# A change to a kernel

A Trainium2 kernel in raw Bass. Each change is traced through the code before it is run; then its result is given, and at the end why.

## The inputs

From the reference program:

~~~python
D_MODEL = 1024
BATCH = 1
SEQ = 1024
DEPTH = 1
DEC_BATCH = 8
DEC_SEQ = 1
PAST_LEN = 512
PAGE_SIZE = 128
R_HEADS = 4
R_DK = 128
R_DV = 256
R_CHUNK = 128
R_ROT_BASE = 10000.0
A_HEADS = 4
A_DQ = 64
A_DV = 2 * A_DQ
A_QBLOCK = 128
ROPE_THETA = 500000.0
ROT_DIM = A_DQ // 4
R_QK_W = R_HEADS * R_DK
R_V_W = R_HEADS * R_DV
A_QK_W = A_HEADS * 2 * A_DQ
A_V_W = A_HEADS * A_DV
_IN_SIZES = (R_QK_W, R_QK_W, R_V_W, A_QK_W, A_QK_W, A_V_W, D_MODEL, D_MODEL)
IN_COLS = sum(_IN_SIZES)
IN_SPLITS = tuple(int(s) for s in np.cumsum(_IN_SIZES)[:-1])
P_HEADS = 8
P_NKEYS = 128
P_NEXPERTS = P_NKEYS * P_NKEYS
P_DKEY = 256
P_TOPK = 16
P_TOKBLOCK = 128
NORM_EPS = 1e-6
SUBLN_EPS = 1e-5
kernel_name = 'retention_diffattn_peer_hybrid_step'
_drawn_inputs = setup_inputs
def setup_inputs(seed: int = 0) -> dict:
    key = jax.random.key(seed)
    ks = jax.random.split(key, 24)
    f32 = jnp.float32
    n_pages = PAST_LEN // PAGE_SIZE
    n_pool = (DEC_BATCH * n_pages * 5) // 4
    def nrm(k, shape, scale):
        return jax.random.normal(k, shape, f32) * scale
    def gain(k, shape):
        return 1.0 + 0.01 * jax.random.normal(k, shape, f32)
    page_table = jax.random.permutation(ks[5], n_pool)[:DEC_BATCH * n_pages].reshape(DEC_BATCH, n_pages).astype(jnp.int32)
    return {
        'x_prompt': nrm(ks[0], (BATCH, SEQ, D_MODEL), 1.0),
        'x_sample': nrm(ks[1], (DEC_BATCH, DEC_SEQ, D_MODEL), 1.0),
        'state_ret': nrm(ks[2], (DEPTH, DEC_BATCH, R_HEADS, R_DK, R_DV), 0.5),
        'cache_k': nrm(ks[3], (DEPTH, n_pool, PAGE_SIZE, A_HEADS, 2 * A_DQ), 1.0),
        'cache_v': nrm(ks[4], (DEPTH, n_pool, PAGE_SIZE, A_HEADS, A_DV), 1.0),
        'page_table': page_table,
        'g_mix': gain(ks[6], (DEPTH, D_MODEL)),
        'w_in': nrm(ks[7], (DEPTH, D_MODEL, IN_COLS), D_MODEL ** -0.5),
        'lam_q1': nrm(ks[8], (DEPTH, A_DQ), 0.1),
        'lam_k1': nrm(ks[9], (DEPTH, A_DQ), 0.1),
        'lam_q2': nrm(ks[10], (DEPTH, A_DQ), 0.1),
        'lam_k2': nrm(ks[11], (DEPTH, A_DQ), 0.1),
        'g_subln': gain(ks[12], (DEPTH, A_DV)),
        'w_br_ret': nrm(ks[13], (DEPTH, R_V_W, D_MODEL), R_V_W ** -0.5),
        'w_br_att': nrm(ks[14], (DEPTH, A_V_W, D_MODEL), A_V_W ** -0.5),
        'w_out': nrm(ks[15], (DEPTH, D_MODEL, D_MODEL), D_MODEL ** -0.5),
        'g_ffn': gain(ks[16], (DEPTH, D_MODEL)),
        'w_query': nrm(ks[17], (DEPTH, D_MODEL, P_HEADS * P_DKEY), D_MODEL ** -0.5),
        'sub_keys': nrm(ks[18], (DEPTH, P_HEADS, 2, P_NKEYS, P_DKEY // 2), (P_DKEY // 2) ** -0.5),
        'expert_u': nrm(ks[19], (DEPTH, P_NEXPERTS, D_MODEL), D_MODEL ** -0.5),
        'expert_v': nrm(ks[20], (DEPTH, P_NEXPERTS, D_MODEL), 0.5),
        'g_final': gain(ks[21], (D_MODEL,)),
    }
def setup_inputs(seed=0):
    import zlib
    import numpy as np
    out = dict(_drawn_inputs(seed))
    spreads = {}
    factors = {'lam_k1': 3.374, 'lam_q2': 3.456, 'g_subln': 65.031, 'g_final': 161.74, 'g_ffn': 18.113}
    for name, (base, spread) in spreads.items():
        noise = np.random.default_rng([zlib.crc32(name.encode()), seed]).standard_normal(out[name].shape)
        drawn = base * np.exp(spread * noise) if base else spread * noise
        out[name] = __import__('jax').numpy.asarray(drawn.astype(out[name].dtype))
    for name, factor in factors.items():
        out[name] = (out[name] * factor).astype(out[name].dtype)
    return out
~~~

## The kernel

This version passes the check below. Parts that the changes do not touch are left out, as marked.

~~~python
from contextlib import ExitStack
import numpy as np
import concourse.bass as bass
from concourse import mybir
from concourse.alu_op_type import AluOpType as ALU
F32 = mybir.dt.float32
F32R = mybir.dt.float32r
U32 = mybir.dt.uint32
I32 = mybir.dt.int32
ACT = mybir.ActivationFunctionType
AX_X = mybir.AxisListType.X
ds = bass.ds
P = 128
D = 1024
KD = D // P
SEQ = 1024
NS = 8
T = SEQ + NS
NT = SEQ // P
BANK = 512
RH, RDK, RDV = 4, 128, 256
AH, ADQ, ADV = 4, 64, 128
ROT = ADQ // 4
PAST, PAGE = 512, 128
NPAGE = PAST // PAGE
POOL = 40
PH, NK, TOPK = 8, 128, 16
WR = 2 * RH * RDK + RH * RDV
WA = 2 * AH * 2 * ADQ + AH * ADV
# ... lines 30 to 36 stand in the diff
UB = 5
WB = 3
FIRST, LT = 2, 5
DT = NT - LT
LOOK, DENSE = LT * P, DT * P
NKS = P // NS
GATES, EXPERTS, FINAL = range(24, 27)
class Chain:
    def __init__(self, eng, sem, base=0):
        self.eng, self.sem, self.base, self.n = eng, sem, base, 0
# ... lines 47 to 50 left out
class Numbers:
    KEPT, STAGES = 52, (48, 48)
    def __init__(self, nc):
        self.nc, first = nc, min(nc.free_semaphores)
        self.all = range(first, first + self.KEPT + sum(self.STAGES))
# ... lines 56 to 60 left out
    def keep(self, name):
        return self.nc.alloc_semaphore(name, next(self.kept))
# ... lines 63 to 70 left out
class Scope(ExitStack):
# ... lines 72 to 75 left out
    def sem(self, name):
        return self.enter_context(self.nc.semaphore(name, next(self.mine)))
    def block(self, last=False):
        return self.enter_context(self.nc.Block(no_gpsimd_drain=not last))
class Memory:
# ... lines 81 to 83 left out
    def place(self, name, shape, first, last=None, dt=F32, top=False):
        last = first if last is None else last
# ... lines 86 to 90 left out
        for lo, hi in taken:
# ... lines 92 to 95 left out
        lo = -at - size if top else at
        self.placed.append((lo, lo + size, first, last))
        self.last = lo
# ... lines 99 to 104 left out
class Ahead:
# ... lines 106 to 112 left out
    def load_ret(self, sp, part, b):
        cols = slice(b * BANK, (b + 1) * BANK)
        sp.dma_start(part.w_ret[b][:, :, :], self.a["w_ret"][:, :, cols]).then_inc(self.ret[b], 16)
    def load_att(self, sp, part, b):
        cols = slice(b * BANK, (b + 1) * BANK)
# ... lines 118 to 133 left out
        self.lo, self.width = tiles[0][1], sum(r for _, _, r in tiles)
# ... lines 135 to 142 left out
    def columns(self, buf, t, rows=P):
        lo = t * P - self.lo
        return buf[:, :, lo:lo + rows]
class Lookup:
    BATCH = 2
    SLOTS = 7
    def __init__(self, nc, a, mem, numbers, h_dram, z_dram, sum_dram, first):
        self.nc, self.a, self.h_dram, self.z_dram, self.sum_dram = nc, a, h_dram, z_dram, sum_dram
# ... lines 151 to 155 left out
        self.z, self.sums = keep("z2_rows", [P, 2, D], first), keep("sums", [P, 2, D], first)
        self.slot = keep("rows", [P, self.SLOTS, 2 * D], first)
        self.landed = [numbers.keep(f"lk_landed{s}") for s in range(self.SLOTS)]
        self.z_in, self.h_in, self.stored = ([numbers.keep(f"lk_{n}{u}") for u in range(2)] for n in (
            "z2_rows_loaded", "h_rows_loaded", "sums_stored"))
        self.dotted, self.gelu_done, self.weighed, self.added = (
            numbers.keep("lk_" + n) for n in ("dotted", "gelu_done", "weighed", "added"))
        self.steps = [(t, k) for t in range(LT) for k in range(PICKS)] + [(LT, k) for k in range(PH)]
        self.batches = len(self.steps) // self.BATCH
# ... lines 165 to 167 left out
    def open_tile(self, pool, t):
        u = t % 2
        if t >= 2:
            pool.wait_ge(self.dotted, PICKS * (t - 1))
        if t < LT:
            pool.dma_start(self.z[:, u, :], self.z_dram[t * P:(t + 1) * P, :]).then_inc(self.z_in[u], 16)
            if t >= 2:
                pool.wait_ge(self.stored[u], 16 * (t // 2))
            pool.dma_start(self.sums[:, u, :], self.h_dram[t * P:(t + 1) * P, :]).then_inc(self.h_in[u], 16)
        else:
            for s in range(NS):
                pool.dma_start(self.z[s * NKS:(s + 1) * NKS, u, :],
                               self.z_dram[SEQ + s, :].partition_broadcast(NKS)).then_inc(self.z_in[u], 16)
    def store_tile(self, pool, t):
        pool.wait_ge(self.added, PICKS * (t + 1))
        pool.dma_start(self.sum_dram[t * P:(t + 1) * P, :], self.sums[:, t % 2, :]).then_inc(self.stored[t % 2], 16)
    def gather(self, pool, n):
        t, k = self.steps[n]
        s = n % self.SLOTS
        if k == 0:
            self.open_tile(pool, t)
# ... lines 189 to 195 stand in the diff
    def dot(self, dve, n):
        t, k = self.steps[n]
        s = n % self.SLOTS
        if k == 0:
            dve.wait_ge(self.z_in[t % 2], 16 * (t // 2 + 1) if t < LT else 16 * (t // 2 + NS))
        dve.wait_ge(self.landed[s], 16 * (n // self.SLOTS + 1))
        u = self.slot[:, s, 0:D]
        self.nc.vector.scalar_tensor_tensor(
            out=u, in0=u, scalar=1.0, in1=self.z[:, t % 2, :], op0=ALU.mult, op1=ALU.mult,
            accum_out=self.w[:, t % 2, k:k + 1]).then_inc(self.dotted, 1)
    def weigh(self, act, b):
        t, k = self.steps[self.BATCH * b]
        act.wait_ge(self.dotted, self.BATCH * (b + 1))
        cols = slice(k, k + self.BATCH)
        self.nc.scalar.activation(self.w[:, t % 2, cols], self.w[:, t % 2, cols],
                                  ACT.Gelu).then_inc(self.gelu_done, 1)
        act.wait_ge(self.gelu_done, b + 1)
        gate = self.gates[:, t, :, :].rearrange("p h k -> p (h k)") if t < LT else self.gates_s
        for c in range(k, k + self.BATCH):
            last = self.nc.scalar.activation(self.w[:, t % 2, c:c + 1], self.w[:, t % 2, c:c + 1], ACT.Copy,
                                             scale=gate[:, c:c + 1])
        last.then_inc(self.weighed, 1)
    def add(self, dve, n):
        t, k = self.steps[n]
        v = self.slot[:, n % self.SLOTS, D:2 * D]
        total = self.sums[:, t % 2, :]
        w = self.w[:, t % 2, k:k + 1]
        dve.wait_ge(self.weighed, n // self.BATCH + 1)
        if k == 0 and t < LT:
            dve.wait_ge(self.h_in[t % 2], 16 * (t // 2 + 1))
        elif k == 0:
            dve.wait_ge(self.stored[t % 2], 16 * (t // 2))
        if k == 0 and t == LT:
            self.nc.vector.tensor_scalar(total, v, w, None, ALU.mult).then_inc(self.added, 1)
        else:
            dve.wait_ge(self.added, n)
            self.nc.vector.scalar_tensor_tensor(out=total, in0=v, scalar=w, in1=total, op0=ALU.mult,
                                                op1=ALU.add).then_inc(self.added, 1)
# ... lines 234 to 256 left out
def build(nc, a, stop=99):
    with ExitStack() as top:
        mem, numbers = Memory(nc), Numbers(nc)
# ... lines 260 to 262 left out
        h_dram, z_dram = dram("h_scratch", [T, D]), dram("z2_row_scratch", [T, D])
        sum_dram, g_dram = dram("row_sum_scratch", [LOOK, D]), dram("gate_scratch", [NK, P, DENSE])
        gs_dram, is_dram = dram("sample_gate_scratch", [PH * NS, NKS]), dram("sample_index_scratch", [PH * NS, NKS], U32)
        ps = top.enter_context(nc.psum_tensor("ps", [P, 8, BANK], F32))
        A, B, C = parts = [Part(0, TILES[:FIRST]), Part(1, TILES[FIRST:LT]), Part(2, TILES[LT:])]
        ident = mem.place("ident", [P, P], A.norm, FINAL)
        lam = mem.place("lam", [P, 1], A.norm, FINAL)
        state = mem.place("ret_state", [P, RH, RDV], A.ret, C.ret)
        look = Lookup(nc, a, mem, numbers, h_dram, z_dram, sum_dram, B.norm)
# ... lines 272 to 275 left out
        C.z = mem.place("zT_C", [P, KD, C.width], B.route, EXPERTS)
        for p in parts:
            p.w_ret, p.w_att = [], []
            for b in range(WR // BANK):
                begin = p.norm if p is A else p.norm - (b < p.banks_early)
# ... lines 281 to 283 left out
        for p in parts:
# ... lines 285 to 293 left out
            p.a = mem.place(f"aT_{p.name}", [P, AH, p.width], p.att, p.merge)
            p.w_query = mem.place(f"w_query_{p.name}", [P, WB, KD, P], p.res, p.route)
            p.w_out = [mem.place(f"w_out_{p.name}{b}", [P, KD, BANK], p.merge, p.res) for b in range(2)]
        ahead = Ahead(a, numbers)
        ahead.U = mem.place("ex_u", [P, UB, KD, P], GATES, EXPERTS)
        picks = [mem.place(n, [P, DENSE], C.route, GATES) for n in ("gT", "iT", "jT")]
        for p in parts:
            lookup = look if p is not A else None
            if p is A:
                norm_phase(nc, a, ps, ident, mem, p, lam, ahead)
            retention_phase(nc, a, ps, ident, mem, p, state, rows_s, ahead, lookup)
            attention_projection(nc, a, ps, ident, mem, p, kT_dram, rows_s, ahead, lookup)
            attention_phase(nc, a, ps, ident, mem, p, lam, ahead if p is not C else None, lookup)
            if p is C:
                sample_phase(nc, a, ps, ident, mem, p, rows_s, lam)
            merge_phase(nc, a, ps, mem, p, ahead, p is C, lookup)
            residual_phase(nc, a, ps, ident, mem, p, ahead, h_dram, z_dram, lookup)
            following = None if p is C else parts[p.index + 1]
# ... lines 312 to 320 stand in the diff
        def sb(n, shape):
            return mem.place(f"mix{half.name}_{n}", shape, half.norm)
        def sem(n):
            return ctx.sem(f"mix{half.name}_{n}")
        gain = sb("gain", [P, KD])
        x, z, junk, st = sb("x", [P, 2, D]), sb("z", [P, 2, D]), sb("junk", [P, D]), sb("st", [P, 2, 4])
        s_const, s_step, s_sum, s_exp = sem("consts_loaded"), sem("lam_step"), sem("lam_sums"), sem("lam_exps")
        lv, lp, le = sb("lam_vectors", [P, 4, ADQ]), sb("lam_products", [P, 2, ADQ]), sb("lam_parts", [P, 4])
        n = 16 * 3
        loaded, squared, mean, root, inverse, scaled, turned, kept = ([sem(f"{x_}{u}") for u in range(2)] for x_ in (
# ... lines 331 to 333 left out
        block = ctx.block()
        @block.sync
        def _(sp):
            for i, u, it, t, lo, rows in tiles:
                if it:
                    sp.wait_ge(scaled[u], it)
                sp.dma_start(x[0:rows, u, :], a["x"][lo:lo + rows, :]).then_inc(loaded[u], 16)
                if i == 1:
                    sp.dma_start(gain[:, :], a["g_mix"]).then_inc(s_const, 16)
                    sp.dma_start(ident[:, :], a["ident"]).then_inc(s_const, 16)
                    sp.dma_start(lv[:, :, :], a["lams"].partition_broadcast(P)).then_inc(s_const, 16)
            for b in range(WR // BANK):
                ahead.load_ret(sp, half, b)
            sp.wait_ge(s_exp, 3)
        @block.scalar
        def _(act):
            for i, u, it, t, lo, rows in tiles:
                act.wait_ge(loaded[u], 16 * it + 16)
                nc.scalar.activation(junk[0:rows, :], x[0:rows, u, :], ACT.Square,
                                     accum_out=st[0:rows, u, 0:1]).then_inc(squared[u], 1)
                act.wait_ge(mean[u], it + 1)
                nc.scalar.activation(st[0:rows, u, 2:3], st[0:rows, u, 1:2], ACT.Sqrt).then_inc(root[u], 1)
            act.wait_ge(s_sum, 1)
            nc.scalar.activation(le[:, 2:4], le[:, 0:2], ACT.Exp).then_inc(s_exp, 1)
        @block.vector
        def _(dve):
            link = Chain(dve, s_step)
            for i, u, it, t, lo, rows in tiles:
                dve.wait_ge(squared[u], it + 1)
                nc.vector.tensor_scalar(st[0:rows, u, 1:2], st[0:rows, u, 0:1], 1.0 / D, EPS,
                                        ALU.mult, ALU.add).then_inc(mean[u], 1)
                dve.wait_ge(root[u], it + 1)
                nc.vector.reciprocal(st[0:rows, u, 3:4], st[0:rows, u, 2:3]).then_inc(inverse[u], 1)
                dve.wait_ge(inverse[u], it + 1)
                if it:
                    dve.wait_ge(turned[u], it)
# ... lines 370 to 381 left out
        def _(pool):
            pool.wait_ge(s_exp, 1)
            nc.gpsimd.tensor_tensor(le[:, 0:1], le[:, 2:3], le[:, 3:4], ALU.subtract).then_inc(s_exp, 1)
            pool.wait_ge(s_exp, 2)
            nc.gpsimd.tensor_scalar(lam[:, :], le[:, 0:1], LAM_INIT, None, ALU.add).then_inc(s_exp, 1)
        @block.tensor
        def _(pe):
            pe.wait_ge(s_const, n)
            for i, u, it, t, lo, rows in tiles:
                pe.wait_ge(scaled[u], it + 1)
                if it:
                    pe.wait_ge(kept[u], it)
                for c in range(KD):
                    last = nc.tensor.transpose(ps[:, 2 * u + c // 4, (c % 4) * P:(c % 4) * P + rows],
                                               z[0:rows, u, c * P:(c + 1) * P], ident[0:rows, 0:rows])
                last.then_inc(turned[u], 1)
def retention_phase(nc, a, ps, ident, mem, half, state, rows_s, ahead, look):
# ... lines 399 to 401 left out
    with Scope(nc) as ctx:
        def sb(n, shape, dt=F32):
            return mem.place(f"ret{half.name}_{n}", shape, half.ret, dt=dt)
        def sem(n):
            return ctx.sem(f"ret{half.name}_{n}")
# ... lines 407 to 416 left out
        junk = sb("junk", [P, RDV])
        st = sb("st", [P, 4, RH])
        s_tab = sem("tables_loaded")
        state_zero, inv, sq_step = sem("state_zero"), sem("inverse"), sem("square_step")
# ... lines 421 to 426 left out
        squares, mean, root, normed = sem("squares"), sem("mean"), sem("root"), sem("normed_ready")
        turned, kept, stored = sem("out_turned"), sem("out_kept"), sem("stored")
# ... lines 429 to 432 left out
        block = ctx.block()
# ... lines 434 to 455 left out
        def _(pool):
            if T0 == 0:
                nc.gpsimd.memset(state[:, :, :], 0.0).then_inc(state_zero, 1)
            if look:
                look.on_pool(pool, HEAD + 3 * M - 1 + TAIL)
# ... lines 461 to 638 left out
def attention_projection(nc, a, ps, ident, mem, half, kT_dram, rows_s, ahead, look):
# ... lines 640 to 644 left out
    with Scope(nc) as ctx:
        def sb(n, shape, dt=F32):
            return mem.place(f"ap{half.name}_{n}", shape, half.proj, dt=dt)
        def sem(n):
            return ctx.sem(f"ap{half.name}_{n}")
        cosa, sina = sb("cos", [P, M + 1, 8]), sb("sin", [P, M + 1, 8])
        NG = 4 * AH
# ... lines 652 to 658 left out
        prods, v_kept, turned, kept = sem("products"), sem("v_kept"), sem("qk_turned"), sem("qk_kept")
        k_stored, v_stored = sem("k_rows_stored"), sem("v_rows_stored")
        block = ctx.block()
# ... lines 662 to 691 left out
        def _(pool):
            if look:
                look.on_pool(pool, HOSTED * M + TAIL)
# ... lines 695 to 774 left out
def attention_phase(nc, a, ps, ident, mem, half, lam, ahead, look):
    KT, VA = half.KT, half.VA
    with Scope(nc) as ctx:
        def sb(n, shape, dt=F32):
            return mem.place(f"at{half.name}_{n}", shape, half.att, dt=dt)
        def sem(n):
            return ctx.sem(f"at{half.name}_{n}")
# ... lines 782 to 785 left out
        sm = sb("sums", [P, 2, 4])
        first, M = half.whole[0][0], len(half.whole)
        o, sq = sb("out", [P, M, AH, ADV]), sb("squares", [P, AH, ADV])
        st = sb("st", [P, 4, M, AH])
        gain = sb("gain", [P, 1])
# ... lines 791 to 793 left out
        turned, kept, summed = sem("weights_turned"), sem("weights_kept"), sem("values_summed")
        chain, squares = sem("chain"), sem("squares")
        out_kept, mean, root = sem("out_kept"), sem("mean"), sem("root")
        normed, out_turned, out_stored = sem("normed"), sem("out_turned"), sem("out_columns_kept")
        SC = float(ADQ) ** -0.5
        steps = [(first + m, h) for m in range(M) for h in range(AH)]
        N = len(steps)
        def score_ps(c, nk):
            return ps[:, 2 * c:2 * c + 2, :].rearrange("p b n -> p (b n)")[:, 0:nk]
        block = ctx.block()
        @block.sync
        def _(sp):
            sp.dma_start(mask[:, :], a["att_mask"]).then_inc(s_tab, 16)
            sp.dma_start(gain[:, :], a["g_subln"]).then_inc(s_tab, 16)
            if ahead:
                for k in range(2):
                    ahead.load_merge(sp, half, k)
        @block.gpsimd
        def _(pool):
            if look:
                look.on_pool(pool, N)
# ... lines 815 to 836 left out
            def values(s):
                t, h = steps[s]
                pe.wait_ge(kept, s + 1)
                m = t - first
                if h == 0 and m >= 2:
                    pe.wait_ge(out_kept, m - 1)
                for b in range(t + 1):
                    last = nc.tensor.matmul(ps[:, 6 + m % 2, h * P:(h + 1) * P], wT[:, s % 2, b * P:(b + 1) * P],
                                            VA[:, b, h * ADV:(h + 1) * ADV], start=(b == 0), stop=(b == t))
                last.then_inc(summed, 1)
# ... lines 847 to 960 left out
def sample_phase(nc, a, ps, ident, mem, half, rows_s, lam):
    J = NS * RH
    R = 2 * J
    with Scope(nc) as ctx:
        def sb(n, shape, dt=F32):
            return mem.place("sa_" + n, shape, half.sample, dt=dt)
        def sem(n):
            return ctx.sem("sa_" + n)
# ... lines 969 to 976 left out
        junk = sb("junk", [J, RDV])
        st = sb("st", [R, 8])
# ... lines 979 to 990 left out
        gain = sb("gain", [P, 1])
        pt = sb("page_table", [1, NS * NPAGE], I32)
        s_tab, s_pt = sem("tables_loaded"), sem("page_table_loaded")
        s_state, state_used, stored = ([sem(f"state_{n}{u}") for u in range(2)] for n in ("loaded", "used", "stored"))
        k_in = [sem(f"key_pages{u}") for u in range(2)]
        v_in = [sem(f"value_pages{u}") for u in range(2)]
# ... lines 997 to 1001 left out
        maxed, exped, p_turned, p_kept, v_used, summed = (sem(n) for n in (
            "maxed", "exped", "probs_turned", "probs_kept", "values_used", "values_summed"))
# ... lines 1004 to 1008 left out
        SCALE, SC = float(RDK) ** -0.5, float(ADQ) ** -0.5
        gamma = [float(np.exp(np.log(1.0 - 2.0 ** (-5.0 - h)))) for h in range(RH)]
        block = ctx.block()
# ... lines 1012 to 1033 left out
            def values(b):
                if b >= 2:
                    sp.wait_ge(v_used, b - 1)
                for pg in range(NPAGE):
                    sp.dma_start(vpg[:, b % 2, pg, :],
                                 a["cache_v"][ds(page(b, pg), 1)].rearrange("o p n -> p (o n)")).then_inc(v_in[b % 2], 16)
# ... lines 1040 to 1047 left out
        def _(pool):
            nc.gpsimd.memset(qz[:, :], 0.0).then_inc(zeroed, 1)
            nc.gpsimd.memset(qb[:, :], 0.0).then_inc(zeroed, 1)
            nc.gpsimd.memset(pz[:, :, :], 0.0).then_inc(zeroed, 1)
# ... lines 1052 to 1219 left out
        def sb(n, shape):
            return mem.place(f"mg{half.name}_{n}", shape, half.merge)
        def sem(n):
            return ctx.sem(f"mg{half.name}_{n}")
        w, sg, pd = half.w_merge, sb("gates", [P, 2, 2, TB]), sb("products", [P, 2, 2, TB])
        ready, gated, mult, merged = (sem(n) for n in ("products_ready", "gates_ready", "gated", "merged"))
        steps = [(k, b) for k in range(KD) for b in range(nb)]
        PER = 3 if nb == 1 else 2
        block = ctx.block()
        @block.sync
        def _(sp):
            for k in range(0 if from_start else 2, KD):
                if k >= 2:
                    sp.wait_ge(ready, nb * (k - 1))
                ahead.load_merge(sp, half, k)
            for b in range(2):
                ahead.load_out(sp, half, b)
        @block.gpsimd
        def _(pool):
            if look:
                look.on_pool(pool, PER * (len(steps) - 1))
# ... lines 1241 to 1256 left out
        def _(act):
            for n, (k, b) in enumerate(steps):
                s, (lo, hi) = n % 2, half.blocks[b]
                if look and n < len(steps) - 1:
                    look.on_act(act, PER)
                act.wait_ge(ready, n + 1)
                if n >= 2:
                    act.wait_ge(merged, n - 1)
                nc.scalar.activation(sg[:, s, :, 0:hi - lo], ps[:, 4 * s:4 * s + 2, 0:hi - lo],
                                     ACT.Sigmoid).then_inc(gated, 1)
        @block.vector
        def _(dve):
            for n, (k, b) in enumerate(steps):
                s, (lo, hi) = n % 2, half.blocks[b]
                if look and n < len(steps) - 1:
                    look.on_dve(dve, PER)
                dve.wait_ge(gated, n + 1)
                nc.vector.tensor_tensor(pd[:, s, :, 0:hi - lo], sg[:, s, :, 0:hi - lo],
                                        ps[:, 4 * s + 2:4 * s + 4, 0:hi - lo], ALU.mult).then_inc(mult, 1)
                dve.wait_ge(mult, n + 1)
                nc.vector.tensor_tensor(half.m[:, k, lo:hi], pd[:, s, 0, 0:hi - lo], pd[:, s, 1, 0:hi - lo],
                                        ALU.add).then_inc(merged, 1)
def residual_phase(nc, a, ps, ident, mem, half, ahead, h_dram, z_dram, look):
    with Scope(nc) as ctx:
        def sb(n, shape):
            return mem.place(f"rs{half.name}_{n}", shape, half.res)
        def sems(n):
            return [ctx.sem(f"rs{half.name}_{n}{u}") for u in range(2)]
        gain = sb("gain_ffn", [P, D])
        x, h, z = sb("x", [P, 2, D]), sb("h", [P, 2, D]), sb("z", [P, 2, D])
        st = sb("st", [P, 2, 4])
        s_gain = ctx.sem(f"rs{half.name}_gain_ffn_loaded")
        x_in, ready, added, out, squared, mean, root, inverse, scaled, z_out, turned, kept = (sems(n) for n in (
            "x_loaded", "product_ready", "added", "stored", "squares_summed", "mean_ready", "root_ready",
            "inverse_ready", "rows_scaled", "rows_stored", "rows_turned", "columns_kept"))
# ... lines 1292 to 1294 left out
        block = ctx.block()
# ... lines 1296 to 1316 left out
        def _(pool):
            if look:
                look.on_pool(pool, 2 * len(tiles))
# ... lines 1320 to 1391 left out
def routing_phase(nc, a, ps, ident, mem, half, following, ahead, look, picks, gs_dram, is_dram):
    MT, TW = len(half.whole), half.width
    NTT = MT
# ... lines 1395 to 1397 left out
    NHT = NTT * PH + HAS_ROWS
    HEAD = 2 if half.index else 0
    with Scope(nc) as ctx:
        def sb(n, shape, dt=F32):
            return mem.place(f"rt{half.name}_{n}", shape, half.route, dt=dt)
        def sem(n):
            return ctx.sem(f"rt{half.name}_{n}")
# ... lines 1405 to 1416 left out
        cs, cs2 = sb("sums", [P, NTT, NSUM]), sc2[:, :, 0:NSUM]
# ... lines 1418 to 1424 left out
        top = sb("top", [P, NHT, TOPK])
# ... lines 1426 to 1448 left out
        shifted, exped, gates_ready, turned, kept = (sem(n) for n in (
            "shifted", "exped", "gates_ready", "turned", "kept"))
        ids_ready, sample_out, sample_in = sem("ids_ready"), sem("sample_picks_stored"), sem("sample_picks_loaded")
        GROUPS = [(lo, min(lo + 4, NTT)) for lo in range(0, NTT, 4)]
        NG = len(GROUPS)
# ... lines 1454 to 1465 left out
        block = ctx.block()
# ... lines 1467 to 1606 left out
        def _(act):
# ... lines 1608 to 1630 left out
            def square_next(pair):
# ... lines 1632 to 1639 left out
                nc.scalar.activation(nst[:, 1, lo:hi], nst[:, 0, lo:hi], ACT.Sqrt, scale=1.0 / D,
                                     bias=neps[:, 0:1]).then_inc(nx_root, 1)
            def scale_next(n, pair):
                act.wait_ge(nx_inv, n + 1)
                for i, t, lo, rows in pair:
                    nc.scalar.activation(nx[0:rows, i % 2, :], nx[0:rows, i % 2, :], ACT.Copy,
                                         scale=nst[0:rows, 2, i:i + 1]).then_inc(nx_scaled, 1)
            def keep_next(pair):
                for i, t, lo, rows in pair:
                    act.wait_ge(nx_turned[i % 2], i // 2 + 1)
                    to = following.columns(following.z, t, rows)
# ... lines 1651 to 1689 left out
        def _(dve):
# ... lines 1691 to 1707 left out
            def head(h, first):
# ... lines 1709 to 1754 left out
                to = top[:, h:NTT * PH:PH, :] if h < PH else top[:, NTT * PH:, :]
# ... lines 1756 to 1791 left out
def gate_phase(nc, a, ps, mem, picks, g_dram, ahead):
    gT, iT, jT = picks
    with Scope(nc) as ctx:
        def sb(n, shape, dt=F32):
            return mem.place("ga_" + n, shape, GATES, dt=dt)
        def sem(n):
            return ctx.sem("ga_" + n)
# ... lines 1799 to 1807 left out
        hot_i, hot_j, weighed, done, kept = (sem(n) for n in (
# ... lines 1809 to 1811 left out
        block = ctx.block()
        @block.gpsimd
        def _(pool):
            nc.gpsimd.iota(io_i[:, :], pattern=[[1, NK]], base=0, channel_multiplier=0).then_inc(io_ready, 1)
            for n in steps:
                s, col = n % SETS, n * GT
                pool.wait_ge(hot_i, n + 1)
                nc.gpsimd.tensor_tensor(oi[:, s, :, :], oi[:, s, :, :],
                                        gT[:, col:col + GT].unsqueeze(2).to_broadcast([P, GT, NK]),
                                        ALU.mult).then_inc(weighed, 1)
        @block.vector
        def _(dve):
# ... lines 1824 to 1826 left out
            def onehots(hot, index, col, ready):
                nc.vector.tensor_tensor(hot, io.unsqueeze(1).to_broadcast([P, GT, NK]),
                                        index[:, col:col + GT].unsqueeze(2).to_broadcast([P, GT, NK]),
                                        ALU.is_equal).then_inc(ready, 1)
# ... lines 1831 to 1837 left out
        def _(pe):
            for n in steps:
                s = n % SETS
                pe.wait_ge(hot_j, n + 1)
                pe.wait_ge(weighed, n + 1)
                if n >= SETS:
                    pe.wait_ge(kept, n - SETS + 1)
                for k in range(GT):
                    last = nc.tensor.matmul(ps[:, 2 * s + k // 4, (k % 4) * NK:(k % 4 + 1) * NK], oj[:, s, k, :],
                                            oi[:, s, k, :], start=True, stop=True)
                last.then_inc(done, 1)
        @block.scalar
        def _(act):
            for n in steps:
                s, part, local = n % SETS, n // PER, n % PER * GT
                act.wait_ge(done, n + 1)
                if part >= 2 and local == 0:
                    act.wait_ge(out[part % 2], 16 * (part // 2))
                nc.scalar.activation(stage[:, part % 2, :, local:local + GT].rearrange("p i t -> p t i"),
                                     ps[:, 2 * s:2 * s + 2, :].rearrange("p b (t i) -> p (b t) i", i=NK),
                                     ACT.Copy).then_inc(kept, 1)
        @block.sync
        def _(sp):
            for n in range(UB):
                ahead.load_u(sp, n)
            for n in range(2 * DT):
# ... lines 1864 to 1892 stand in the diff
                sp.wait_ge(h_ready, n - UB + 1)
                ahead.load_u(sp, n)
            def load_g(n):
                if n >= GB:
# ... lines 1897 to 2065 stand in the diff
    pos[0:NT] = np.arange(SEQ, dtype=f).reshape(NT, P)
    pos[NT] = PAST
    base = (f(1.0) / (f(10000.0) ** np.linspace(0.0, 1.0, RDK // 2, dtype=f))).astype(f)
    ang = (pos[:, :, None] * base).astype(f)
    inv = (f(500000.0) ** (-np.arange(0, ROT, 2, dtype=f) / f(ROT))).astype(f)
    ang_a = (pos[:, :, None] * inv).astype(f)
    decay = np.log(1.0 - 2.0 ** (-5.0 - np.arange(RH)))
    m, l = np.arange(P)[:, None], np.arange(P)[None, :]
    maskT = np.where((l >= m)[:, None, :], np.exp(decay[None, :, None] * np.maximum(l - m, 0)[:, None, :]), 0.0)
    qdec = np.broadcast_to(np.exp(decay[:, None] * (np.arange(P) + 1.0)), (P, RH, P))
# ... lines 2076 to 2081 left out
    return {
        "ident": np.eye(P), "ret_cos": np.cos(ang), "ret_sin": np.sin(ang), "att_cos": np.cos(ang_a),
# ... lines 2084 to 2091 left out
def lay_out(i):
    c = np.ascontiguousarray
    w_in = np.asarray(i["w_in"])[0]
    cols = np.cumsum([0, 512, 512, 1024, 512, 512, 512, D, D])
    rows = lambda w: w.reshape(-1, P, w.shape[1]).transpose(1, 0, 2)
    blocks = lambda w: w.reshape(-1, P, w.shape[1] // P, P).transpose(2, 1, 0, 3)
    U = np.asarray(i["expert_u"])[0]
# ... lines 2099 to 2134 left out
~~~

## The check

Each version is built for the chip and then run in the instruction-level simulator with its race detector on. The run must end, and the outputs must be finite and agree with the reference within bounds. A version can fail by a data race, a semaphore race, a deadlock, NaN or inf, wrong values, a read of memory that it has not written, or a refusal by the build. The simulator fills memory that was never written with NaN and refuses most reads of bytes that still belong to an earlier tile. The race detector takes semaphore waits and drains, with what follows from them, as order. Queue order serves between TensorE's matmuls and transposes, except in the row-tile case below; on another engine it does not order a compute instruction's write after an earlier compute instruction's read, whatever the distance. It also counts as data races, when nothing orders them, two engines on one PSUM bank and 32-partition quadrant, reads included; two matmuls from different row tiles of one tiling mode into one bank and quadrant; and two Pool instructions in which different Q7 cores both read or both write the same 16 partitions, the cores being counted from each operand's start partition. A wait on an engine's compute instruction covers its earlier compute instructions. Most reads of SBUF or PSUM bytes last written under another tensor's name are refused, padding included.

## Change 1, to the kernel above

~~~diff
--- before.py
+++ after.py
@@ -30,7 +30,6 @@
 EPS, SUB_EPS = 1e-6, 1e-5
 LAM_INIT = 0.8 - 0.6
 NEG = -1e30
-GC = 4
 TILES = [(t, t * P, P) for t in range(NT)] + [(NT, SEQ, NS)]
 PICKS = PH * TOPK
 MERGED = 3 * KD + AH
@@ -189,7 +188,7 @@
         index = self.ids[:, t, k:k + 1] if t < LT else self.ids_s[:, k:k + 1]
         if n >= self.SLOTS:
             pool.wait_ge(self.added, n - self.SLOTS + 1)
-        if t and k == min(self.SLOTS, PH) - 1:
+        if 0 < t < LT and k == min(self.SLOTS, PH) - 1:
             self.store_tile(pool, t - 1)
         pool.indirect_dma_start(out=self.slot[:, s, :], out_offset=None, in_=self.a["expert_uv"],
                                 in_offset=bass.IndirectOffsetOnAxis(ap=index, axis=0)).then_inc(self.landed[s], 16)
@@ -312,9 +311,10 @@
             routing_phase(nc, a, ps, ident, mem, p, following, ahead, look, picks if p is C else None, gs_dram, is_dram)
             look.routed = len(look.steps) if p is C else PICKS * p.end
         gate_phase(nc, a, ps, mem, picks, g_dram, ahead)
-        accT = mem.place("accT", [P, KD, DENSE], EXPERTS, FINAL)
-        expert_phase(nc, a, ps, mem, C, g_dram, accT, ahead, look)
-        final_phase(nc, a, ps, ident, mem, accT, look, h_dram, sum_dram)
+        last_rows = [mem.place(n, [P, w], EXPERTS, FINAL) for n, w in (
+            ("final_gain", D), ("pick_sum", NS), ("sample_h_rows", D))]
+        expert_phase(nc, a, ps, ident, mem, C, g_dram, h_dram, sum_dram, last_rows, ahead, look)
+        final_phase(nc, a, ps, ident, mem, last_rows, look)
         numbers.done()
 def norm_phase(nc, a, ps, ident, mem, half, lam, ahead):
     with Scope(nc) as ctx:
@@ -1864,29 +1864,44 @@
                 sp.wait_ge(kept, PER * (n + 1))
                 sp.dma_start(g_dram[:, :, n * HT:(n + 1) * HT].rearrange("i j t -> j i t"),
                              stage[:, n % 2, :, :]).then_inc(out[n % 2], 16)
-def expert_phase(nc, a, ps, mem, half, g_dram, accT, ahead, look):
-    NG = NK // GC
+def expert_phase(nc, a, ps, ident, mem, half, g_dram, h_dram, sum_dram, last_rows, ahead, look):
     GB = 4
-    HB, FB = 4, 4
+    SETTLED = 4
+    LAG = 5
+    RING = 8
+    GATHERED = LT - 1
     zD = half.z[:, :, 0:DENSE]
+    gain, pick_sum, hs = last_rows
     with Scope(nc) as ctx:
         def sb(n, shape):
             return mem.place("ex_" + n, shape, EXPERTS)
         def sem(n):
             return ctx.sem("ex_" + n)
         U = ahead.U
-        V = sb("v", [P, 2 * GC, D])
+        H = mem.place("ex_h_rows", [P, DT, D], EXPERTS, top=True)
+        V = sb("v", [P, RING, D])
         G = sb("gates", [P, GB, DENSE])
-        A = sb("a", [P, 2 * GC, DENSE])
-        v_in = [sem(f"v_loaded{s}") for s in range(2 * GC)]
+        A = sb("a", [P, RING, DENSE])
+        rows, junk = sb("gathered_rows", [P, GATHERED, D]), sb("junk", [P, D])
+        st, eps = sb("st", [P, 4, GATHERED]), sb("eps", [P, 1])
+        v_in = [sem(f"v_loaded{s}") for s in range(RING)]
         g_in = [sem(f"gates_loaded{s}") for s in range(GB)]
-        h_ready, gelu, weighed, f_ready, f_added = (sem(n) for n in (
-            "hidden_ready", "gelu_done", "weighed", "f_ready", "f_added"))
+        h_ready, gelu, weighed, f_ready, h_in, rest_in, rows_in = (sem(n) for n in (
+            "hidden_ready", "gelu_done", "weighed", "values_done", "h_rows_loaded", "last_rows_loaded",
+            "gathered_rows_loaded"))
+        eps_ready, sq, root, inv, ready, out = (sem(n) for n in (
+            "eps_ready", "squares", "root", "inverse", "rows_ready", "stored"))
         rest = look.left()
         OPENING = 4
         later = rest - OPENING
         share = [later * (n + 1) // NK - later * n // NK for n in range(NK)]
+        behind = look.batches - later
+        CLOSE = 2 + next(n for n in range(NK) if look.BATCH * (behind + sum(share[0:n])) >= PICKS * GATHERED + 24)
         block = ctx.block()
+        def bank(n):
+            return n if n < SETTLED else n % 2
+        def before(n):
+            return n - SETTLED if SETTLED <= n < SETTLED + 2 else n - 2
         @block.sync
         def _(sp):
             def load_u(n):
@@ -1897,169 +1912,170 @@
                     sp.wait_ge(weighed, n - GB + 1)
                 sp.dma_start(G[:, n % GB, :], g_dram[n]).then_inc(g_in[n % GB], 16)
             def load_v(n):
-                g = n // GC
-                if g >= 2:
-                    sp.wait_ge(f_ready, KD * (g - 1))
-                sp.dma_start(V[:, n % (2 * GC), :], a["expert_v"][n * P:(n + 1) * P, :]
-                             ).then_inc(v_in[n % (2 * GC)], 16)
+                if n >= RING:
+                    sp.wait_ge(f_ready, n - RING + 1)
+                sp.dma_start(V[:, n % RING, :], a["expert_v"][n * P:(n + 1) * P, :]).then_inc(v_in[n % RING], 16)
+            sp.dma_start(H[:, :, :], h_dram[LOOK:SEQ, :].rearrange("(t p) d -> p t d", p=P)).then_inc(h_in, 16)
             for u in range(2):
                 sp.wait_ge(ahead.gates_stored[u], 16 * DT)
             for n in range(GB - 1):
                 load_g(n)
-            for n in range(GC):
-                load_v(n)
+            load_v(0)
             for n in range(NK):
                 if n and n + UB - 1 < NK:
                     load_u(n + UB - 1)
                 if n + GB - 1 < NK:
                     load_g(n + GB - 1)
-                if n >= GC:
-                    load_v(n)
+                if n + 1 < NK:
+                    load_v(n + 1)
+                if n == RING:
+                    sp.dma_start(gain[:, :], a["g_final"].partition_broadcast(P)).then_inc(rest_in, 16)
+                    sp.dma_start(pick_sum[:, :], a["pick_sum"]).then_inc(rest_in, 16)
+                    sp.dma_start(hs[0:NS, :], h_dram[SEQ:T, :]).then_inc(rest_in, 16)
+                if n == CLOSE:
+                    for t in range(GATHERED):
+                        sp.wait_ge(look.stored[t % 2], 16 * (t // 2 + 1))
+                        sp.dma_start(rows[:, t, :], sum_dram[t * P:(t + 1) * P, :]).then_inc(rows_in, 16)
+                if n == CLOSE + 10:
+                    for t in range(GATHERED):
+                        sp.wait_ge(ready, t + 1)
+                        sp.dma_start(a["o_y_p"][t * P:(t + 1) * P, :], rows[:, t, :]).then_inc(out, 16)
+            sp.wait_ge(rest_in, 48)
+            sp.wait_ge(out, 16 * GATHERED)
         @block.gpsimd
         def _(pool):
+            nc.gpsimd.memset(eps[:, :], EPS).then_inc(eps_ready, 1)
             look.on_pool(pool, rest)
         @block.tensor
         def _(pe):
             def hidden(n):
                 pe.wait_ge(ahead.u[n % UB], 16 * (n // UB + 1))
-                if n >= HB:
-                    pe.wait_ge(weighed, n - HB + 1)
+                if n >= SETTLED:
+                    pe.wait_ge(weighed, before(n) + 1)
                 for k in range(KD):
-                    last = nc.tensor.matmul(ps[:, n % HB, 0:DENSE], U[:, n % UB, k, :], zD[:, k, :],
+                    last = nc.tensor.matmul(ps[:, bank(n), 0:DENSE], U[:, n % UB, k, :], zD[:, k, :],
                                             start=(k == 0), stop=(k == KD - 1))
                 last.then_inc(h_ready, 1)
-            def values(g):
-                pe.wait_ge(weighed, GC * (g + 1))
-                for c in range(GC):
-                    pe.wait_ge(v_in[(GC * g + c) % (2 * GC)], 16 * (g // 2 + 1))
-                for m in range(KD):
-                    if KD * g + m >= FB:
-                        pe.wait_ge(f_added, KD * g + m - FB + 1)
-                    for c in range(GC):
-                        s = (GC * g + c) % (2 * GC)
-                        last = nc.tensor.matmul(ps[:, HB + m % FB, 0:DENSE], V[:, s, m * P:(m + 1) * P], A[:, s, :],
-                                                start=(c == 0), stop=(c == GC - 1))
-                    last.then_inc(f_ready, 1)
-            for g in range(NG):
-                for c in range(GC):
-                    hidden(GC * g + c)
-                if g:
-                    values(g - 1)
-            values(NG - 1)
+            def begin(t):
+                for c in range(2):
+                    nc.tensor.matmul(ps[:, 2 + 2 * t + c, :], ident[:, :], H[:, t, c * BANK:(c + 1) * BANK],
+                                     start=True, stop=False)
+            def values(n):
+                s = n % RING
+                pe.wait_ge(weighed, n + 1)
+                pe.wait_ge(v_in[s], 16 * (n // RING + 1))
+                for t in range(DT):
+                    for c in range(2):
+                        last = nc.tensor.matmul(ps[:, 2 + 2 * t + c, :], A[:, s, t * P:(t + 1) * P],
+                                                V[:, s, c * BANK:(c + 1) * BANK], start=False, stop=(n == NK - 1))
+                last.then_inc(f_ready, 1)
+            for n in range(SETTLED):
+                hidden(n)
+            pe.wait_ge(h_in, 16)
+            for t in range(1, DT):
+                begin(t)
+            for n in range(SETTLED, NK):
+                hidden(n)
+                if n == LAG:
+                    pe.wait_ge(weighed, SETTLED)
+                    begin(0)
+                if n >= LAG:
+                    values(n - LAG)
+            for n in range(NK - LAG, NK):
+                values(n)
         @block.scalar
         def _(act):
             for n in range(NK):
                 act.wait_ge(h_ready, n + 1)
-                nc.scalar.activation(ps[:, n % HB, 0:DENSE], ps[:, n % HB, 0:DENSE], ACT.Gelu).then_inc(gelu, 1)
+                nc.scalar.activation(ps[:, bank(n), 0:DENSE], ps[:, bank(n), 0:DENSE], ACT.Gelu).then_inc(gelu, 1)
                 look.on_act(act, share[n] + (n < OPENING))
+                if n == CLOSE + 3:
+                    act.wait_ge(eps_ready, 1)
+                    for t in range(GATHERED):
+                        act.wait_ge(rows_in, 16 * GATHERED)
+                        if t:
+                            act.wait_ge(sq, t)
+                        nc.scalar.activation(junk[:, :], rows[:, t, :], ACT.Square,
+                                             accum_out=st[:, 0, t:t + 1]).then_inc(sq, 1)
+                    act.wait_ge(sq, GATHERED)
+                    nc.scalar.activation(st[:, 1, :], st[:, 0, :], ACT.Sqrt, scale=1.0 / D,
+                                         bias=eps[:, 0:1]).then_inc(root, 1)
         @block.vector
         def _(dve):
             def weigh(n):
-                g = n // GC
+                s = n % RING
                 dve.wait_ge(gelu, n + 1)
                 dve.wait_ge(g_in[n % GB], 16 * (n // GB + 1))
-                if g >= 2:
-                    dve.wait_ge(f_ready, KD * (g - 1))
-                nc.vector.tensor_tensor(A[:, n % (2 * GC), :], ps[:, n % HB, 0:DENSE], G[:, n % GB, :],
+                if n >= RING:
+                    dve.wait_ge(f_ready, n - RING + 1)
+                nc.vector.tensor_tensor(A[:, s, :], ps[:, bank(n), 0:DENSE], G[:, n % GB, :],
                                         ALU.mult).then_inc(weighed, 1)
-            def total(g, m):
-                dve.wait_ge(f_ready, KD * g + m + 1)
-                if g == 0:
-                    nc.vector.tensor_copy(accT[:, m, :], ps[:, HB + m % FB, 0:DENSE]).then_inc(f_added, 1)
-                else:
-                    dve.wait_ge(f_added, KD * (g - 1) + m + 1)
-                    nc.vector.tensor_tensor(accT[:, m, :], accT[:, m, :], ps[:, HB + m % FB, 0:DENSE],
-                                            ALU.add).then_inc(f_added, 1)
             look.on_dve(dve, OPENING)
             for n in range(NK):
-                g, c = n // GC, n % GC
                 weigh(n)
-                if g:
-                    for m in range(KD * c // GC, KD * (c + 1) // GC):
-                        total(g - 1, m)
                 look.on_dve(dve, share[n])
-            for m in range(KD):
-                total(NG - 1, m)
+                if n == CLOSE + 4:
+                    dve.wait_ge(root, 1)
+                    nc.vector.reciprocal(st[:, 2, :], st[:, 1, :]).then_inc(inv, 1)
+                t = n - (CLOSE + 5)
+                if 0 <= t < GATHERED:
+                    dve.wait_ge(inv, 1)
+                    dve.wait_ge(rest_in, 48)
+                    nc.vector.scalar_tensor_tensor(out=rows[:, t, :], in0=rows[:, t, :], scalar=st[:, 2, t:t + 1],
+                                                   in1=gain[:, :], op0=ALU.mult, op1=ALU.mult).then_inc(ready, 1)
             look.adds(dve, look.batches - 1)
-def final_phase(nc, a, ps, ident, mem, accT, look, h_dram, sum_dram):
-    NTT = NT + 1
-    PE_TILES = [(t, lo, r) for t, lo, r in TILES if t >= LT]
+def final_phase(nc, a, ps, ident, mem, last_rows, look):
+    gain, pick_sum, hs = last_rows
+    N = DT + 2
     with Scope(nc) as ctx:
         def sb(n, shape):
             return mem.place("fn_" + n, shape, FINAL)
-        rows, gain, junk, st = sb("rows", [P, NTT, D]), sb("gain", [P, D]), sb("junk", [P, D]), sb("st", [P, 4, NTT])
-        pick_sum = sb("pick_sum", [P, NS])
-        s_h = [ctx.sem(f"fn_h_loaded{u}") for u in range(2)]
-        s_g, s_ps, turned, added, sq, mean, root, inv, ready, out = (ctx.sem("fn_" + x) for x in (
-            "gain_loaded", "pick_sum_loaded", "turned", "added", "squares", "mean", "root", "inverse",
-            "rows_ready", "stored"))
+        rows, junk, st, eps = sb("rows", [P, N, D]), sb("junk", [P, D]), sb("st", [P, 3, N]), sb("eps", [P, 1])
+        summed, sq, root, inv, ready, out, eps_ready = (ctx.sem("fn_" + x) for x in (
+            "sample_sums", "squares", "root", "inverse", "rows_ready", "stored", "eps_ready"))
+        def flat(b, r):
+            return ps[0:r, b:b + 2, :].rearrange("p b n -> p (b n)")
+        places = ([(look.sums[:, (LT - 1) % 2, :], P, a["o_y_p"][LOOK - P:LOOK, :])]
+                  + [(flat(2 + 2 * t, P), P, a["o_y_p"][LOOK + t * P:LOOK + (t + 1) * P, :]) for t in range(DT)]
+                  + [(flat(0, NS), NS, a["o_y_s"])])
         block = ctx.block(last=True)
         @block.sync
         def _(sp):
-            for t, lo, r in TILES:
-                if t >= 2:
-                    sp.wait_ge(s_h[t % 2], 16 * (t // 2))
-                if t < LT:
-                    sp.wait_ge(look.stored[t % 2], 16 * (t // 2 + 1))
-                sp.dma_start(rows[0:r, t, :], (sum_dram if t < LT else h_dram)[lo:lo + r, :]).then_inc(s_h[t % 2], 16)
-                if t == 1:
-                    sp.dma_start(gain[:, :], a["g_final"].partition_broadcast(P)).then_inc(s_g, 16)
-                    sp.dma_start(pick_sum[:, :], a["pick_sum"]).then_inc(s_ps, 16)
-            for t, lo, r in TILES:
-                sp.wait_ge(ready, t + 1)
-                sp.dma_start(a["o_y_p"][lo:lo + r, :] if t < NT else a["o_y_s"], rows[0:r, t, :]).then_inc(out, 16)
-            sp.wait_ge(out, 16 * NTT)
+            for i, (_, r, to) in enumerate(places):
+                sp.wait_ge(ready, i + 1)
+                sp.dma_start(to, rows[0:r, i, :]).then_inc(out, 16)
+            sp.wait_ge(out, 16 * N)
+        @block.gpsimd
+        def _(pool):
+            nc.gpsimd.memset(eps[:, :], EPS).then_inc(eps_ready, 1)
         @block.tensor
         def _(pe):
-            for t, lo, r in PE_TILES:
-                if t - LT >= 4:
-                    pe.wait_ge(added, t - LT - 3)
-                for k in range(KD):
-                    if t < NT:
-                        last = nc.tensor.transpose(ps[0:r, 2 * (t % 4) + k // 4, (k % 4) * P:(k % 4 + 1) * P],
-                                                   accT[:, k, lo - LOOK:lo - LOOK + r], ident[:, :])
-                    elif k < 2:
-                        pe.wait_ge(s_ps, 16)
-                        last = nc.tensor.matmul(ps[0:r, 2 * (t % 4) + k, :], pick_sum[:, :],
-                                                look.sums[:, LT % 2, k * BANK:(k + 1) * BANK], start=True, stop=True)
-                last.then_inc(turned, 1)
+            for c in range(2):
+                cols = slice(c * BANK, (c + 1) * BANK)
+                nc.tensor.matmul(ps[0:NS, c, :], ident[0:NS, 0:NS], hs[0:NS, cols], start=True, stop=False)
+                last = nc.tensor.matmul(ps[0:NS, c, :], pick_sum[:, :], look.sums[:, LT % 2, cols],
+                                        start=False, stop=True)
+            last.then_inc(summed, 1)
         @block.scalar
         def _(act):
-            for t, lo, r in TILES:
-                if t < LT:
-                    act.wait_ge(s_h[t % 2], 16 * (t // 2 + 1))
-                else:
-                    act.wait_ge(added, t - LT + 1)
-                if t:
-                    act.wait_ge(sq, t)
-                nc.scalar.activation(junk[0:r, :], rows[0:r, t, :], ACT.Square,
-                                     accum_out=st[0:r, 0, t:t + 1]).then_inc(sq, 1)
-                act.wait_ge(mean, t + 1)
-                nc.scalar.activation(st[0:r, 2, t:t + 1], st[0:r, 1, t:t + 1], ACT.Sqrt).then_inc(root, 1)
+            act.wait_ge(eps_ready, 1)
+            for i, (src, r, _) in enumerate(places):
+                if i == N - 1:
+                    act.wait_ge(summed, 1)
+                if i:
+                    act.wait_ge(sq, i)
+                nc.scalar.activation(junk[0:r, :], src, ACT.Square, accum_out=st[0:r, 0, i:i + 1]).then_inc(sq, 1)
+                act.wait_ge(sq, i + 1)
+                nc.scalar.activation(st[0:r, 1, i:i + 1], st[0:r, 0, i:i + 1], ACT.Sqrt, scale=1.0 / D,
+                                     bias=eps[0:r, 0:1]).then_inc(root, 1)
         @block.vector
         def _(dve):
-            def add(t, lo, r):
-                if t < LT:
-                    return
-                dve.wait_ge(s_h[t % 2], 16 * (t // 2 + 1))
-                dve.wait_ge(turned, t - LT + 1)
-                dst = rows[0:r, t, :].rearrange("p (b n) -> p b n", n=BANK)
-                nc.vector.tensor_tensor(dst, dst, ps[0:r, 2 * (t % 4):2 * (t % 4) + 2, :], ALU.add).then_inc(added, 1)
-            def scale(t, lo, r):
-                dve.wait_ge(sq, t + 1)
-                nc.vector.tensor_scalar(st[0:r, 1, t:t + 1], st[0:r, 0, t:t + 1], 1.0 / D, EPS, ALU.mult,
-                                        ALU.add).then_inc(mean, 1)
-                dve.wait_ge(root, t + 1)
-                nc.vector.reciprocal(st[0:r, 3, t:t + 1], st[0:r, 2, t:t + 1]).then_inc(inv, 1)
-                dve.wait_ge(inv, t + 1)
-                dve.wait_ge(s_g, 16)
-                nc.vector.scalar_tensor_tensor(out=rows[0:r, t, :], in0=rows[0:r, t, :], scalar=st[0:r, 3, t:t + 1],
+            for i, (src, r, _) in enumerate(places):
+                dve.wait_ge(root, i + 1)
+                nc.vector.reciprocal(st[0:r, 2, i:i + 1], st[0:r, 1, i:i + 1]).then_inc(inv, 1)
+                dve.wait_ge(inv, i + 1)
+                nc.vector.scalar_tensor_tensor(out=rows[0:r, i, :], in0=src, scalar=st[0:r, 2, i:i + 1],
                                                in1=gain[0:r, :], op0=ALU.mult, op1=ALU.mult).then_inc(ready, 1)
-            add(*TILES[0])
-            for tile, following in zip(TILES, TILES[1:]):
-                add(*following)
-                scale(*tile)
-            scale(*TILES[-1])
 def tables():
     f = np.float32
     pos = np.zeros((NT + 1, P), f)
~~~

### Trace

1. The diff, hunk by hunk.
 - `GC` is removed.
 - `gather`: `store_tile` runs only for `0 < t < LT`, so tile 4 is not stored.
 - `build`: `accT` goes; `last_rows` (`final_gain`, `pick_sum`, `sample_h_rows`) lives EXPERTS to FINAL.
 - `expert_phase` set-up: rings of 8 for V and A, `H`, `rows`, `junk`, `st`, `eps`, new semaphores, `CLOSE`, `bank`, `before`.
 - `expert_phase` engines: SP loads and stores; PE accumulates in PSUM banks 2–7; ACT and DVE normalise tiles 0–3.
 - `final_phase`: five places, read from SBUF sums and PSUM.

2. Lookup storage. Does anything still need tile 4's store? `open_tile(4)` waits `stored[0]` >= 32 (tiles 0, 2). The sample `add` waits `stored[1]` >= 16*(5//2) = 32 (tiles 1, 3). Tile 3 is stored at t=4, k=6. The new `rows` loads wait 16, 16, 32, 32. Tile 2's store comes after Pool's `open_tile(2)` waited for 16, so no two stores share a semaphore in flight. Tile 4 stays in `sums[:, 0]`, the sample sums in `sums[:, 1]`; final reads exactly those.

3. Hidden banks. `bank`: 0, 1, 2, 3, then n%2. `before(4)=0`, `before(5)=1`, `before(6)=4`, `before(7)=5`, `before(127)=125`. hidden(4) waits `weighed` >= 1 and overwrites bank 0, read by weigh(0). hidden(6) waits >= 5, which is weigh(4) on bank 0. hidden(127) waits >= 126, which is weigh(125) on bank 1. ACT's Gelu on the same bank precedes that weigh. Each reuse is ordered.

4. Accumulators. begin(1) and begin(2) write banks 4–7 after `h_in`; no hidden uses them. begin(0) writes banks 2 and 3 at n=5 after `weighed` >= 4, which covers weigh(2) and weigh(3). Could a later `start=True` erase the partial sum? Per the Trainium skill's PSUM page, the first matmul's flag clears bits for its own bank and quadrants only. Each begin writes all 512 columns on 128 partitions, setting every bit, and hidden's starts fall in banks 0 and 1. The values matmuls therefore add. Product: A [experts, tokens] transposed against V [experts, 512] gives [tokens, columns]; identity against `H` seeds the residual rows. That replaces transposed accT plus h, with the same result.

5. Rings. values(n) bumps `f_ready` once. load_v(8) waits 1, load_v(127) waits 120, i.e. values(119) on the same slot 7. weigh(127) waits 120 likewise. `v_in[s]` waits 16*(n//8+1). G reuse waits weigh(n-4). U load at iteration n waits `h_ready` >= n, hidden(n-1), the same slot mod 5. All rings close.

6. Does a cycle form at the start? DVE does four lookup batches before weigh(0); its adds need ACT's iterations 0–2 or so, which need hidden(0..3). Those four take free banks without a wait, and U slots 0–4 come from the gate phase. PE then waits `h_in`, SP's first DMA. hidden(4) waits weigh(0), which follows the opening. G(3) is loaded at SP iteration 0. In the steady state PE's iteration n needs weigh(n-2) and issues values(n-5); weigh(n) needs values(n-8), issued at PE iteration n-3; SP's load_v(n+1) needs values(n-7). Every arrow points backward.

7. `CLOSE`. Batches total (5*128+8)/2 = 324. The condition is 2*(behind+sum) >= 536, or 268 batches, leaving 56. With later at most 320, the n found is at most about 106, so `CLOSE`+10 is at most about 118, below 128. SP blocks at `CLOSE` for tile 3's store, which needs 512 adds. Loads already issued reach U `CLOSE`+4, G `CLOSE`+3, V `CLOSE`+1, so DVE can pass iteration `CLOSE`-3, by which 536 dots are done; the 24-step slack covers the lag of the adds and the gather of step 518. The exact lag inside `on_dve` is left out.

8. Normalising tiles 0–3. ACT at `CLOSE`+3 waits `rows_in` >= 64, all four loads, issued by SP at `CLOSE`. Squares are chained by `sq`; Sqrt waits `sq` >= 4 and `eps_ready`. DVE at `CLOSE`+4 waits `root`; gelu for that iteration comes after ACT's root, so there is no cycle. Scaling at `CLOSE`+5..+8 waits `inv` and `rest_in` 48, the full sum of three loads issued at SP n=8. DVE's in-place write of `rows` follows the Squares through `root`. SP at `CLOSE`+10 waits `ready`, and its closing `out` >= 64 drains the stores.

9. Final, PSUM side. Places 1–3 are banks 2–3, 4–5, 6–7; place 4 is banks 0–1 on 8 partitions. DVE reads place i only after `root` i+1, while ACT has moved to i+1: different banks. PE writes banks 0–1 alone, and ACT waits `summed` before reading them. Is anything ordering values(127) before ACT's read, as nobody waits `f_ready` 128? The block's end does: its argument `no_gpsimd_drain` exempts only Pool, and the unchanged `sums` handoff from DVE's last adds to PE uses the same boundary. `scalar_tensor_tensor` has one PSUM input, the other in SBUF, which the PSUM page permits.

10. Final, sample matmuls. Identity with K=8 then `pick_sum` with K=128, both into partitions 0–7 of one bank. Are they different row tiles? Both start at row 0 and overlap in rows 0–31, and they are not two tiles of one tiling mode, so queue order applies. The first sets bits on 512 columns, the second adds. `hs` is read only on its eight written partitions.

11. Writers and names. `gain`, `pick_sum`, `hs` are DMA-written under these names and waited. Could the name `pick_sum` clash with the input's? `ident` already shares its key with an input in passing code. `H` reads h_dram rows 640–1023, written by part C's residual phase blocks earlier. New expert semaphores: 8+4+7+6 = 25, under 48.

12. Space at EXPERTS, bytes: U 20480, V 32768, G 6144, A 12288, rows 16384, junk 4096, st and eps 68, H 12288, last rows 8224, lookup z, sums and slot 73728, C.z 12544, ident and lam 516: 199528. Lookup ids, gates and weights, whose shapes are left out, come to about 6200. That is near 205.7 thousand against about 208 KiB, about 7 KiB spare. Fragmentation inside `place` is not visible; the old `accT` leaves 12288 bytes and `H` goes at the top.

13. Weighing. No printed line yields a race, a cycle or an unwritten read. The riskiest new access is the accumulation seeded by begin(0) in banks 2–3, closed by `pe.wait_ge(weighed, SETTLED)`. The remaining doubt is a placement hole for the new expert buffers. The forecast is a pass.

Verdict before the run: it passes the check (chance of passing: 83 in 100).

### Result

The version read memory that it had not written, or went out of bounds.

~~~text
RuntimeError: Attempt to read data for sbuf tensor ga_stage_13825 (id: 303) accessed memory that's potentially conflicting with
  - ex_eps_14753 (line 98, 
~~~

## Trying a fix

The message says a read of `ga_stage_13825` (id 303) met bytes conflicting with `ex_eps_14753`; the cut text gives line 98 under the latter. The gate phase's last readers of `stage` are the stores to `g_dram`. Only SP waits for them, in the next block, through `ahead.gates_stored` at 16 * DT = 48 each. Pool's new `memset(eps)` opens that block with no such wait, so it can take the stage bytes while a store still reads them. This repair puts both counts before the memset. Moving it after `look.on_pool` would risk a cycle, since ACT needs `eps_ready` while later gathers still need adds. The new load of `H` also stands before SP's waits, and its placement against `stage` is not printed. It moves behind them.

~~~diff
--- before.py
+++ after.py
@@ -1916,7 +1916,7 @@
                     sp.wait_ge(f_ready, n - RING + 1)
                 sp.dma_start(V[:, n % RING, :], a["expert_v"][n * P:(n + 1) * P, :]).then_inc(v_in[n % RING], 16)
-            sp.dma_start(H[:, :, :], h_dram[LOOK:SEQ, :].rearrange("(t p) d -> p t d", p=P)).then_inc(h_in, 16)
             for u in range(2):
                 sp.wait_ge(ahead.gates_stored[u], 16 * DT)
+            sp.dma_start(H[:, :, :], h_dram[LOOK:SEQ, :].rearrange("(t p) d -> p t d", p=P)).then_inc(h_in, 16)
             for n in range(GB - 1):
                 load_g(n)
@@ -1945,4 +1945,6 @@
         @block.gpsimd
         def _(pool):
+            for u in range(2):
+                pool.wait_ge(ahead.gates_stored[u], 16 * DT)
             nc.gpsimd.memset(eps[:, :], EPS).then_inc(eps_ready, 1)
             look.on_pool(pool, rest)
~~~

Each parity gets three stores, so 48 is the full count and both `eps` and `H` are first written after every stage read. The stores are issued in the gate block and need nothing from the expert block, so neither wait can close a cycle. PE still waits `h_in` after four hidden products. No buffer or semaphore is added. What remains is a second fault that the first hid, such as the `CLOSE` lag or a value error in the final rows. Chance of passing: 84 in 100.

The patched version passed the check.

The pass confirms the `memset(eps)` diagnosis and cures the fault; it was not run on a chip. Moving `H` was not tested alone, so an overlap of `H` with `stage` is unproven. "Only SP waits for them" goes too far: ACT's `act.wait_ge(out[part % 2], 16 * (part // 2))` covers the first four of six. That `out` is `gates_stored` is inferred. Pool's lookups and `H` lose their overlap with the stores; a wait closing SP's gate block would also do.

## Why change 1 failed

The deciding rule is in the check text: most reads of SBUF or PSUM bytes last written under another tensor's name are refused. Here a store still had to read `stage` when the memset wrote `eps` over its bytes. The Trainium skill's DMA page makes only the full semaphore count completion, so a chip could store EPS in place of a gate. Before the change, SP's `G` and `V` loads stood behind its wait, and the writes of `A` and `accT` followed from those loads.

The trace in hindsight. No step took up the write of `eps`. Step 8 used it only as a read, "Sqrt waits `sq` >= 4 and `eps_ready`", and step 11, on writers, left it out. It was assumed that a new buffer is free once its phase begins.

The printed code gave a sign against that: SP needs `gates_stored` before it loads G and V, so gate stores may still be in flight when the block opens. Step 12 added up bytes and feared only a missing hole. It did not ask whose bytes the hole held, though its near-full total made reuse of `stage` likely.

Step 6 accepted the `H` load, issued before the `gates_stored` wait, with the same question unasked. The patched version moves that load behind the wait. Step 13's "No printed line yields a race" therefore went further than the checks made.

To carry over. When a phase gains a scratch buffer written at once by an engine, check which earlier tile may hold those bytes and whether the new write is ordered after the DMA still reading them, by the engine's own wait or through another's. A wait on SP's queue covers only what follows on SP or depends on it.
